# A change to a kernel

A Trainium2 kernel in raw Bass. Each change is traced through the code before it is run; then its result is given, and at the end why.

## The inputs

From the reference program:

~~~python
D_MODEL = 1024
BATCH = 1
SEQ = 1024
DEPTH = 2
GRID_W = 64
CTX_LEN = 256
HEAD_DIM = 64
ROPE_THETA = 10000.0
EPS = 1e-6
Q_BLOCK = 128
NEG_INF = -1e30
ATTN_SCALE = HEAD_DIM ** -0.5
A_HEADS = 8
A_KV_HEADS = 2
B_HEADS = 8
B_KV_HEADS = 2
B_WINDOW = 128
C_WIDTH = 512
C_CONV = 31
D_HEADS = 8
NA_KH = 8
NA_KW = 16
A_Q = A_HEADS * HEAD_DIM
A_KV = A_KV_HEADS * HEAD_DIM
B_Q = B_HEADS * HEAD_DIM
B_KV = B_KV_HEADS * HEAD_DIM
D_W = D_HEADS * HEAD_DIM
EVEN_WIDTHS = (A_Q, A_KV, A_KV, A_Q, B_Q, B_KV, B_KV, B_Q)
ODD_WIDTHS = (C_WIDTH, C_WIDTH, C_WIDTH, D_W, D_W, D_W, D_W)
EVEN_IN = sum(EVEN_WIDTHS)
ODD_IN = sum(ODD_WIDTHS)
EVEN_MIX = A_Q + B_Q
ODD_MIX = C_WIDTH + D_W
DEPTH_2 = 1
CHUNK = 64
N_MIXERS = 4
GLA_HEADS = 4
GLA_DK = (D_MODEL // 2) // GLA_HEADS
GLA_DV = D_MODEL // GLA_HEADS
GLA_GATE_RANK = 16
GLA_TAU = 16.0
GLA_IN = 2 * GLA_HEADS * GLA_DK + 2 * GLA_HEADS * GLA_DV + GLA_GATE_RANK
POOL_WINDOWS = (2, 4, 8, 16)
POOL_GROUPS = len(POOL_WINDOWS)
def setup_inputs(seed=0):
    out = dict(first_inputs(seed))
    for name, value in second_inputs(seed + 1).items():
        if name != "x":
            out[name + "_2"] = value
    return out
def setup_inputs(seed=0):
    import zlib
    import numpy as np
    out = dict(_drawn_inputs(seed))
    spreads = {}
    factors = {'mod_b': 3.976,
     'norm_g': 5.072,
     'a_q_gain': 8.0,
     'a_k_gain': 8.0,
     'b_sink': 8.0,
     'c_dw_b': 8.0,
     'c_ln_g': 7.54,
     'c_ln_b': 8.0,
     'd_rpb': 8.0,
     'ffn_norm_w_2': 4.266,
     'final_norm_w_2': 2.838,
     'gla_norm_w_2': 4.95,
     'ffn_conv_b_2': 4.321}
    for name, (base, spread) in spreads.items():
        noise = np.random.default_rng([zlib.crc32(name.encode()), seed]).standard_normal(out[name].shape)
        drawn = base * np.exp(spread * noise) if base else spread * noise
        out[name] = __import__('jax').numpy.asarray(drawn.astype(out[name].dtype))
    for name, factor in factors.items():
        out[name] = (out[name] * factor).astype(out[name].dtype)
    return out
~~~

## The kernel

This version passes the check below. Parts that the changes do not touch are left out, as marked.

~~~python
from contextlib import ExitStack
import concourse.bass as bass
from concourse import mybir
from concourse.alu_op_type import AluOpType as ALU
ACT = mybir.ActivationFunctionType
F32 = mybir.dt.float32
AX_X = mybir.AxisListType.X
P = 128
LAT, CTX, D = 1024, 256, 1024
TOK = LAT + CTX
KT = D // P
BANK = 512
# ... lines 13 to 15 left out
WSLOTS = 4
# ... lines 17 to 20 left out
GRID = 64
D_LOCAL = 10 * GRID
D_BASE = [min(max(2 * j - 4, 0), 6) for j in range(QT)]
D_CLASS = [0, 1, 2, 2, 2, 2, 3, 4]
MOD0 = 16
# ... lines 26 to 28 left out
GBASE, NW = {}, 0
for _n, _c in STREAM:
    GBASE[_n] = NW
    NW += _c
# ... lines 33 to 36 left out
for _n, _c in VEC:
    VOFF[_n] = NV
    NV += _c
RPB_ROWS, RPB_PAD = 20, 64
def RPB_AT(h, e):
    return RPB_PAD + (h * RPB_ROWS + e) * 31 + 15
# ... lines 43 to 49 stand in the diff
DOWN_H = 8
OD_WALL = [*range(8), *range(20, 24), *range(16, 20), *range(12, 16), *range(24, 28), *range(8, 12)]
def wall_tile(g):
    i, j = g - GBASE["od"], g - GBASE["evB"]
    if 0 <= j < len(EVB_ORDER):
        return GBASE["evB"] + EVB_WALL.index(EVB_ORDER[j])
    return GBASE["od"] + OD_WALL[i] if 0 <= i < len(OD_WALL) else g
def product_tiles():
    out = [("n0", "nrm", 0), ("mod0", "mod", 0)]
    for ph in ("evA", "evB"):
        for m in range(5):
            out.append((ph, "qk", m))
            if ph == "evA" and m >= 1:
                out.append((ph, "ssq", m - 1))
# ... lines 64 to 70 stand in the diff
    out += v[:2] + [("od", "lnm", 0)] + v[2:4] + [("od", "lnv", 0)] + v[4:]
    out += [("odO", "res", m) for m in range(2)]
    out += [("n2", "nrm", 0), ("n3", "nrm", 0)]
    out += [("gla", "glr", 0)]
    for m in range(4):
        out += [("gla", "z", m)] + [("gla", "v", 4 * m + i) for i in range(4)]
    out += [("glaO", "res", m) for m in range(2)]
# ... lines 78 to 80 left out
TILES = product_tiles()
TINDEX = {key: t for t, key in enumerate(TILES)}
EVB_ORDER = ["q0", "L0", "L1", "q1", "L2", "q2", "L3", "q3", "L4", "L5", "k", "L6", "v", "L7", "g0", "g1", "g2", "g3"]
EVB_WALL = ["q0", "q1", "q2", "q3", "k", "v", "g0", "L0", "L1", "g1", "L2", "L3", "g2", "L4", "L5", "g3", "L6", "L7"]
PARTS = [(k, c, n) for k in range(KT) for c, n in ((0, 512), (512, 512), (LAT, CTX))]
EARLY_PARTS = [x for x in PARTS if x[0] < 4 or x[1] == 0]
# ... lines 87 to 111 left out
def program(nc, wall, wdown, wglr, wgate2, vec, xl_in, xc_in, consts, ropes, bmask, dmask, rpb, out):
    with ExitStack() as ctx:
# ... lines 114 to 117 left out
        XL = sb("x_lat", [P, KT, LAT])
        XC = sb("x_ctx", [P, KT * CTX])
        XCv = XC[:, :].rearrange("p (k n) -> p k n", k=KT)
# ... lines 121 to 124 left out
        MOD = sb("modulation", [P, 2, 24, 2])
# ... lines 126 to 130 left out
        MODRAW = sb("modulation_raw", [P, 24, 2])
# ... lines 132 to 134 left out
        ps = ctx.enter_context(nc.psum_tensor("ps", [P, 8 * BANK], F32))
        def area(off, *shape):
            n = 1
            for x in shape:
                n *= x
            assert off + n <= ARENA, (off, n)
            v = A[:, off:off + n]
            if len(shape) == 2:
                v = v.rearrange("p (a b) -> p a b", a=shape[0])
            return v
        def vcol(name, i=0, n=1):
            return V[:, VOFF[name] + i:VOFF[name] + i + n]
        W = area(0, WSLOTS, KT * P).rearrange("p s (k m) -> p s k m", k=KT)
# ... lines 148 to 150 left out
        G = area(22016, KT, TOK)
# ... lines 152 to 209 left out
        GAIN23 = MODRAW[:, 0:4, :].rearrange("p a b -> p (a b)")
        UP_FIRST = [0, 6 * BANK]
        def pair_banks(q):
            if q < PAIR0["up"]:
                j = q - max(x for x in PAIR0.values() if x <= q) + (PAIR0["gla"] <= q < PAIR0["glaR"])
# ... lines 215 to 219 left out
        EV_IN = (H[:, 0:4, 0:512], H[:, 0:4, 512:LAT], H[:, 4:8, 0:512], H[:, 4:8, 512:LAT])
        EV_CTX = ps[:, 7 * BANK:8 * BANK]
        def ev_banks(j):
            return [ps[:, x * BANK:(x + 1) * BANK] for x in range(3 * j, 3 * j + 3)]
# ... lines 224 to 229 stand in the diff
            q -= PAIR0["od"]
            if q < 3:
                return "conv", U[:, q + 1, PAD:PAD + LAT], SG
            kind = ("dk", "dq", "cg", "dg")[(q - 3) // 2]
# ... lines 234 to 236 left out
        def r_step(p, product):
            n = 28 * p + 4 * product + 3
# ... lines 239 to 246 left out
        w_in = [sem(f"weights_in_slot{i}") for i in range(WSLOTS)]
        w_mod = sem("mod_weights_used")
# ... lines 249 to 251 left out
        ps_ready = sem("product_ready")
        ps_free = [sem(f"product_slot{i}_free") for i in range(2)]
# ... lines 254 to 257 left out
        x_in = [sem(f"residual_pair{i}_in") for i in range(KT // 2)]
# ... lines 259 to 268 left out
        late_mod_read = sem("late_modulation_sums_read")
        rows_in_sbuf = sem("modulation_rows_in_sbuf")
        x_done = sem("residual_written")
# ... lines 272 to 322 left out
        h_sums = sem("up_token_half_sums_ready")
        w_sums = sem("up_weight_sums_ready")
        d_ctx = sem("grid_context_keys_ready")
        u_c11 = sem("up_block11_parts_ready")
        u_u2 = sem("up_second_sum_ready")
        u_u3 = sem("up_third_sum_ready")
        u_c12 = sem("up_block12_parts_ready")
        c11_read = sem("up_block11_read")
        u_copied = sem("up_sums_copied")
        c2_read = sem("up_blocks21_22_read")
        x_added = sem("residual_first_block22_part_added")
        c12_read = sem("up_block12_read")
        def slot(t):
            return (t % 2) * SLOT
        def tile(ph, kind, i=0):
            t = TINDEX[(ph, kind, i)]
            return t, slot(t)
# ... lines 340 to 414 left out
        RES_T = [area(4096 + i * 2048, 2048).rearrange("p (k n) -> p k n", k=4) for i in range(4)]
# ... lines 416 to 441 left out
        TB, OB = 6 * BANK, 7 * BANK
# ... lines 443 to 447 left out
        def ring_of(g):
            i = g - GBASE["evO"]
            return g if i < 0 else g - 24 if i >= 32 else GBASE["evO"] + i // 4
# ... lines 451 to 453 left out
        def even_weight(ph, name):
            order = EVB_ORDER if ph == "evB" else [x for x in EVB_WALL if x[0] != "L"]
            return GBASE[ph] + order.index(name)
# ... lines 457 to 459 left out
        def late_weights(i):
            if i < 8:
                g = even_weight("evB", f"L{i}")
                return W[:, ring_of(g) % WSLOTS], (w_in[ring_of(g) % WSLOTS], 16 * (ring_of(g) // WSLOTS + 1))
            i -= 8
            return area(18560 + 1024 * (i % 3), KT, P), (late_in[i % 3], 16 * (i // 3 + 1))
        def weights_done(g):
            ph = next(n for n, c in STREAM if GBASE[n] <= g < GBASE[n] + c)
            i = g - GBASE[ph]
# ... lines 469 to 474 stand in the diff
                kind, m = name[0], int(name[1:] or 4)
                if kind == "L":
                    return late_t, m + 1
                if kind == "g":
                    return u_c12, PAIR0[ph] + m // 2 + 1
# ... lines 480 to 482 left out
            elif ph == "od" and 2 <= i < 24:
                return u_u2, PAIR0["od"] + i // 2
            elif ph == "od":
                key = (ph, "cgl" if i == 0 else "cv", 0) if i < 2 else (ph, "v", TOK // P - 1)
            elif ph == "gla" and (i < 4 or 12 <= i < 16):
                return u_u2, PAIR0["gla"] + (i // 2 if i < 4 else i // 2 - 4) + 1
# ... lines 489 to 503 left out
        def _(sp):
            for dst, src in ((V[:, :], vec), (CST[:, :], consts)):
                sp.dma_start(dst, src).then_inc(first_loads, 16)
            def load_weight(g):
                r = ring_of(g)
                if r >= WSLOTS:
                    s, v = weights_done(in_ring_at(r - WSLOTS))
                    sp.wait_ge(s, v)
                sp.dma_start(A[:, (r % WSLOTS) * 1024:(r % WSLOTS + 1) * 1024], wall[wall_tile(g)]).then_inc(w_in[r % WSLOTS], 16)
            for g in range(NW):
                if g == MOD0 + 2:
                    sp.dma_start(ROPE, ropes).then_inc(rope_in, 16)
                if g == GBASE["evO"]:
# ... lines 517 to 519 left out
                    for m in range(WSLOTS):
                        load_weight(g + 4 * m)
                    sp.wait_ge(soft["B"]["mixed"], 10)
                    for m in range(KT):
                        if m < KT // 2:
                            sp.dma_start(XCv[:, 2 * m:2 * m + 2, :], xc_in[:, 2 * m:2 * m + 2, :]).then_inc(x_in[m], 16)
                            sp.dma_start(XL[:, 2 * m:2 * m + 2, :], xl_in[:, 2 * m:2 * m + 2, :]).then_inc(x_in[m], 16)
                        for i in range(3 * m, 3 * m + 3):
                            if m:
# ... lines 529 to 536 stand in the diff
                        sp.dma_start(x_store[:, k:k + 2, :], XL[:, k:k + 2, :]).then_inc(x_saved, 16)
                if g == GBASE["odO"] + WSLOTS:
                    sp.wait_ge(x_saved, 16 * (KT // 2))
                    sp.wait_ge(d_mixed, QT)
                    for k in range(0, KT, 2):
                        sp.dma_start(XL[:, k:k + 2, :], x_store[:, k:k + 2, :]).then_inc(x_in[k // 2], 16)
                if g == GBASE["gla"] + 12:
                    sp.wait_ge(x_scaled, KT)
                    for k in range(0, KT, 2):
                        sp.dma_start(x_store[:, k:k + 2, :], XL[:, k:k + 2, :]).then_inc(x_saved, 16)
                if g == GBASE["glaO"] + 2:
                    sp.wait_ge(u_u3, PAIR0["glaR"] + 4)
                    sp.dma_start(XL[:, 0:2, :], x_store[:, 0:2, :]).then_inc(x_in[0], 16)
                if g == GBASE["glaO"] + 4:
                    for k in range(2, KT, 2):
                        sp.dma_start(XL[:, k:k + 2, :], x_store[:, k:k + 2, :]).then_inc(x_in[k // 2], 16)
                if not 0 <= g - GBASE["evO"] < 32:
                    load_weight(g)
                if g in FIRST_X:
                    k = 2 * FIRST_X.index(g)
                    sp.dma_start(XL[:, k:k + 2, :], xl_in[:, k:k + 2, :]).then_inc(x_in[k // 2], 16)
                    sp.dma_start(XCv[:, k:k + 2, :], xc_in[:, k:k + 2, :]).then_inc(x_in[k // 2], 16)
                if g in (GBASE["up"], GBASE["up"] + 1, GBASE["up"] + 2, GBASE["up"] + 3):
                    k = 2 * (g - GBASE["up"])
                    sp.wait_ge(x_done, X_BASE["n4"] + k + 2)
                    sp.dma_start(x_store[:, k:k + 2, :], XL[:, k:k + 2, :]).then_inc(x_saved, 16)
# ... lines 563 to 613 left out
        def _(pool):
            def gate_weight_sums(ph):
                for j in range(2):
                    q = PAIR0[ph] + j
                    a1, a2 = [W[:, ring_of(even_weight(ph, f"g{2 * j + x}")) % WSLOTS] for x in range(2)]
# ... lines 619 to 630 left out
                    pool.wait_ge(u_u2, q + 1)
                    pool.tensor_tensor(EV_S24, a1[:, 4:8, :], EV_S24, ALU.subtract).then_inc(w_sums, 1)
# ... lines 633 to 650 left out
                        one = total
                    pool.tensor_tensor(total, one, ring[n % len(ring)], ALU.add).then_inc(at["pooled"], 1)
            prob_sums(soft["A"])
            pool.wait_ge(soft["A"]["mixed"], 10)
# ... lines 655 to 660 stand in the diff
                s = cls % 2
                qt = D_CLASS.index(cls)
                if cls >= 2:
                    last = max(i for i in range(QT) if D_CLASS[i] == cls - 2)
# ... lines 665 to 669 left out
                if cls == 1:
                    pool.wait_ge(ps_ready, TINDEX[("od", "v", TOK // P - 1)] + 1)
# ... lines 672 to 688 left out
            for q in range(PAIR0["od"], PAIR0["od"] + OD_PAIRS):
# ... lines 690 to 692 left out
                a1, a2 = [W[:, ring_of(x) % WSLOTS] for x in (g1, g2)]
# ... lines 694 to 709 left out
            def output_weight_sums(ph):
                for q in range(PAIR0[ph], PAIR0[ph] + RES_PAIRS):
                    g = GBASE[ph] + 2 * (q - PAIR0[ph] + 1)
                    a1, a2 = W[:, ring_of(g + 1) % WSLOTS], W[:, ring_of(g) % WSLOTS]
# ... lines 714 to 735 left out
            for j in range(4):
                q, g = PAIR0["gla"] + j, GBASE["gla"] + KQ_WALL[j]
                a1, a2 = [W[:, ring_of(g + x) % WSLOTS] for x in range(2)]
# ... lines 739 to 755 left out
            for p in range(4):
                q, g = PAIR0["glaR"] + p, GBASE["gla"] + 16 + 2 * p
                a1, a2 = [W[:, ring_of(g + x) % WSLOTS] for x in range(2)]
# ... lines 759 to 771 left out
            for j in range(UP_PAIRS):
                q = PAIR0["up"] + j
                g = GBASE["up"] + 2 * (j + 1)
                a1, a2 = [W[:, ring_of(g + x) % WSLOTS] for x in range(2)]
# ... lines 776 to 811 left out
        def _(pe):
# ... lines 813 to 815 left out
            def wait_weight(g):
                pe.wait_ge(w_in[ring_of(g) % WSLOTS], 16 * (ring_of(g) // WSLOTS + 1))
            def product(key, g, rhs, chunks, k_ready=None):
                t, o = tile(*key)
                wait_weight(g)
                wait_slot(t)
                for k in range(KT):
                    if k_ready:
                        pe.wait_ge(*k_ready(k))
                    for c, n in chunks:
                        mm = pe.matmul(ps[:, o + c:o + c + n], W[:, ring_of(g) % WSLOTS, k, :], rhs(k, c, n),
                                       start=(k == 0), stop=(k == KT - 1))
                mm.then_inc(ps_ready, 1)
            def block_product(bank, weights, tokens, start):
                for k in range(4):
                    mm = pe.matmul(ps[:, bank * BANK:(bank + 1) * BANK], weights[:, k, :], tokens[:, k, :],
                                   start=(start and k == 0), stop=(k == 3), skip_group_check=True)
                return mm
            full = ((0, 512), (512, 512), (LAT, CTX))
# ... lines 835 to 891 left out
            def late_modulation(i0, n):
                if n_late[0]:
                    pe.wait_ge(late_mod_read, n_late[0])
                n_late[0] += 1
                for i in range(n):
                    pe.wait_ge(late_t, i0 + i + 1)
                    for a in range(2):
                        mm = pe.matmul(ps[:, TB + 4 * i + 2 * a:TB + 4 * i + 2 * a + 2],
                                       LATE_T[:, late_buffer(i0 + i), a * P:(a + 1) * P], ONES[:, 0:2], start=True, stop=True)
                    mm.then_inc(w_mod, 1)
            def product_part(key, g, rhs, at, part):
                t, o = tile(*key)
                k, c, n = part
                if at == 0:
                    wait_weight(g)
                    wait_slot(t)
                return pe.matmul(ps[:, o + c:o + c + n], W[:, ring_of(g) % WSLOTS, k, :], rhs(k, c, n),
                                 start=(k == 0), stop=(k == KT - 1), skip_group_check=True)
            def gate_pair(ph, j, between):
                q = PAIR0[ph] + j
                g1, g2 = [even_weight(ph, f"g{2 * j + x}") for x in range(2)]
                a1, a2 = [W[:, ring_of(g) % WSLOTS] for g in (g1, g2)]
                h11, _, h21, h22 = EV_IN
                bank0, bank1, bank2 = [3 * j + x for x in range(3)]
                b0, b1, b2 = ev_banks(j)
# ... lines 917 to 973 left out
            def output_pairs(ph, t_next):
# ... lines 975 to 980 left out
                q0 = PAIR0[ph]
                for q in range(q0, q0 + RES_PAIRS):
# ... lines 983 to 985 left out
                    a1, a2 = W[:, ring_of(g + 1) % WSLOTS], W[:, ring_of(g) % WSLOTS]
# ... lines 987 to 1010 left out
            def grid_attention(t_next):
# ... lines 1012 to 1014 left out
                def scores(u):
                    qt, j = divmod(u, HEADS // 2)
                    b0 = D_BASE[qt] * GRID
# ... lines 1018 to 1079 left out
            def soft_attention(ph, at, tail_part, tail_parts):
# ... lines 1081 to 1115 left out
                for i, (st, ahead) in enumerate(zip(at["plan"], at["plan"][1:] + [{}])):
# ... lines 1117 to 1133 left out
                    if "PV" in st:
# ... lines 1135 to 1141 left out
                        for kv in range(2):
                            for half in range(2):
# ... lines 1144 to 1146 left out
                                mm = pe.matmul(ps[r, o:o + 256], VE[:, kt, 64 * kv:64 * kv + 64], heads,
                                               start=(j == 0 and kv == 0), stop=(j == len(groups[g]["keys"]) - 1),
                                               skip_group_check=True)
# ... lines 1150 to 1176 left out
            def q_part(x):
                mm = product_part(("evB", "qk", 0), even_weight("evB", "q0"), hrow, x, PARTS[x])
                if x == len(PARTS) - 1:
                    mm.then_inc(ps_ready, 1)
            def grow(k, c, n):
                return G[:, k, c:c + n]
            def output_part(x):
# ... lines 1184 to 1186 left out
                product_part(("evO", "res", 1), GBASE["evO"] + 4, grow, x, EARLY_PARTS[x])
            even_half("evA", True)
            soft_attention("evA", soft["A"], q_part, len(PARTS))
            pe.wait_ge(soft["A"]["mixed"], 10)
# ... lines 1191 to 1206 stand in the diff
            for x, kind in enumerate(("cgl", "cv")):
                product(("od", kind, 0), g0 + x, hrow, lat, None if x else (lambda k: (h_ready, 8 + k + 1)))
            def od_last_part(q):
                pe.wait_ge(c2_read, 2 * q + 1)
                block_product(pair_banks(q)[2], OD_S[3], H[:, 4:8, 512:LAT], False).then_inc(u_c12, 1)
            for q in range(PAIR0["od"], PAIR0["od"] + OD_PAIRS):
# ... lines 1213 to 1217 left out
                a1, a2 = [W[:, ring_of(x) % WSLOTS] for x in (g1, g2)]
                b = pair_banks(q)
                if j == 1:
                    for s in range(2):
                        pe.wait_ge(ps_free[s], (TINDEX[("od", "v", 0)] + 1 - s) // 2)
                if j >= 2:
                    pe.wait_ge(c11_read, q - 1)
# ... lines 1225 to 1229 left out
                block_product(b[0], a1[:, 0:4, :], H[:, 0:4, 0:512], True).then_inc(u_c11, 1)
# ... lines 1231 to 1251 left out
                t, o = tile("od", "lnm")
# ... lines 1253 to 1259 left out
                t, o = tile("od", "lnv")
# ... lines 1261 to 1273 left out
                t, o = tile("od", "v", i)
# ... lines 1275 to 1301 left out
            def kq_product(j, between):
# ... lines 1303 to 1305 left out
                a1, a2 = [W[:, ring_of(g + x) % WSLOTS] for x in range(2)]
# ... lines 1307 to 1333 left out
                        o = tile("gla", "v", n + x)[1] + q * P
# ... lines 1335 to 1342 left out
            t, _ = tile("gla", "glr")
# ... lines 1344 to 1355 left out
            q0 = PAIR0["gla"]
# ... lines 1357 to 1361 left out
                t, o = tile("gla", "z", m)
# ... lines 1363 to 1377 left out
                    t, o = tile("gla", "v", n)
# ... lines 1379 to 1413 left out
            def r_quarter(bank, weights, tokens, k, start):
                return pe.matmul(bank, weights[:, k, :], tokens[:, k, :], start=(start and k == 0), stop=(k == 3),
                                 skip_group_check=True)
            def r_part(n):
                p, x = divmod(n, 28)
                product, k = divmod(x, 4)
                q, g = qr + p, g0 + 16 + 2 * p
                a1, a2 = [W[:, ring_of(g + x) % WSLOTS] for x in range(2)]
# ... lines 1422 to 1504 left out
                t, o = tile("glaO", "res", m)
# ... lines 1506 to 1541 left out
            for j in range(UP_PAIRS):
# ... lines 1543 to 1546 left out
                a1, a2 = [W[:, ring_of(g + x) % WSLOTS] for x in range(2)]
# ... lines 1548 to 1583 left out
            for p in range(KT // 2):
# ... lines 1585 to 1590 left out
                if p < 2:
                    pe.wait_ge(c12_read, q - 1)
                down_product(b[1], a12, d21, True, False)
                pe.wait_ge(u_copied, 3 * (q - 1))
                down_product(b[0], a11, d11, True, True).then_inc(u_c11, 1)
                pe.wait_ge(w_sums, 4 * q + 1)
                if p == 0:
                    pe.wait_ge(h_sums, h_done + 1)
                else:
                    pe.wait_ge(c12_read, q)
# ... lines 1601 to 1603 left out
                if p == 0:
                    pe.wait_ge(h_sums, h_done + 3)
                down_product(b[0], DOWN_S2, DOWN_T2, False, True).then_inc(u_u2, 1)
# ... lines 1607 to 1609 left out
                down_product(b[1], DOWN_R[0], rest[0], False, True)
                if p == 0:
                    pe.wait_ge(h_sums, h_done + 4)
                down_product(b[2], a22, DOWN_T4, True, False)
                down_product(b[2], DOWN_R[1], rest[0], False, True)
# ... lines 1615 to 1621 stand in the diff
                    pe.wait_ge(h_sums, h_done + 5)
                down_product(b[0], s3, DOWN_T3, False, True).then_inc(u_u3, 1)
                pe.wait_ge(c2_read, 2 * q + 1)
                pe.wait_ge(w_sums, 4 * q + 4)
                down_product(b[3], DOWN_S4, d22, False, False)
                down_product(b[3], DOWN_R[0], rest[1], False, True).then_inc(u_c12, 1)
            norm_sums("n5")
        @block.scalar
        def _(act):
# ... lines 1631 to 1635 left out
            def ready(ph, kind, i=0):
                t, o = tile(ph, kind, i)
                act.wait_ge(ps_ready, t + 1)
                return t, o
            used = [0]
            def squares(ph):
                for k in range(KT):
                    if ph in X_BASE:
                        act.wait_ge(x_done, X_BASE[ph] + k + 1)
                    if ph == "n0":
                        act.wait_ge(x_in[k // 2], 32)
# ... lines 1647 to 1677 left out
            def even_half(ph, first):
# ... lines 1679 to 1703 left out
                for j in range(2):
                    q = PAIR0[ph] + j
                    first_gate, second_gate = ev_gates(ph, j)
                    b0, b1, b2 = ev_banks(j)
# ... lines 1708 to 1844 left out
            t, _ = ready("gla", "glr")
# ... lines 1846 to 1851 left out
            def kq_parts(j):
                q = PAIR0["gla"] + j
                first, second = kq_pair(j)
                b0 = pair_banks(q)[0] * BANK
# ... lines 1856 to 1944 left out
            for j in range(UP_PAIRS):
                i, q = j + 1, PAIR0["up"] + j
                b0 = pair_banks(q)[0] * BANK
# ... lines 1948 to 1968 left out
        def _(dve):
# ... lines 1970 to 1984 left out
            def add_squares(ph, k):
                if k == 0 or (k == KT - 1 and ph != "n0"):
                    return
                w = TOK if ph in NORM_CTX else LAT
                dve.wait_ge(sq_ready, SQ_BASE[ph] + k + 1)
                if k >= 2:
                    dve.wait_ge(sq_used, SQU_BASE[ph] + k - 1)
                dve.tensor_tensor(NRS(ph)[:, 0:w], NRS(ph)[:, 0:w], NSQ(ph, k)[:, 0:w], ALU.add).then_inc(sq_used, 1)
                if ph == "n2":
                    dve.wait_ge(fsq_ready, k + 1)
                    if k >= 2:
                        dve.wait_ge(fsq_used, k - 1)
                    dve.tensor_tensor(NRS("n3"), NRS("n3"), NSQ("n3", k), ALU.add).then_inc(fsq_used, 1)
# ... lines 1998 to 2009 left out
            def input_sums(h11, h12, h21, h22, sums, done):
                for i in range(4):
                    input_sum(i, h11, h12, h21, h22, sums, done)
# ... lines 2013 to 2073 left out
            def kq_first_block_12(j):
                q = PAIR0["gla"] + j
                first = kq_pair(j)[0]
                b2 = pair_banks(q)[2] * BANK
# ... lines 2078 to 2080 left out
            def kq_sums(j):
                q = PAIR0["gla"] + j
                first, second = kq_pair(j)
                b0, b1, b2, b3 = [ps[:, x * BANK:(x + 1) * BANK] for x in pair_banks(q)]
# ... lines 2085 to 2108 left out
            def late_rows(i0, n):
                w = late_weights(i0)[0]
                if n == 3:
                    w = area(18560, 3, KT * P).rearrange("p t (k m) -> p t k m", k=KT)
                for i in range(i0, i0 + n):
                    s, v = late_weights(i)[1]
                    dve.wait_ge(s, v)
                    ahead = 3 if i < 11 else 6
                    if i >= ahead:
                        dve.wait_ge(w_mod, MOD0 + i - ahead + 1)
                for k in range(KT):
                    for a in range(2):
                        r = late_buffer(i0)
                        t = LATE_T[:, r, a * P:(a + 1) * P] if n == 1 else LATE_T[:, r:r + 3, a * P:(a + 1) * P]
                        x = w[:, k, :] if n == 1 else w[:, :, k, :]
                        if k == 0:
                            ins = dve.tensor_scalar(t, x, SC[:, k, a:a + 1], None, ALU.mult)
                        else:
                            dve.wait_ge(late_d, n_late_d[0] - 1)
                            ins = dve.scalar_tensor_tensor(t, x, SC[:, k, a:a + 1], t, ALU.mult, ALU.add)
                        n_late_d[0] += 1
                        ins.then_inc(late_d, 1)
                dve.wait_ge(late_d, n_late_d[0])
                dve.engine_nop().then_inc(late_t, n)
# ... lines 2133 to 2148 left out
            def even_half(ph, first):
# ... lines 2150 to 2176 left out
                for j in range(2):
                    q = PAIR0[ph] + j
                    first_gate, second_gate = ev_gates(ph, j)
                    b0, b1, b2 = ev_banks(j)
# ... lines 2181 to 2246 left out
            def soft_attention(at):
# ... lines 2248 to 2251 left out
                def subtract(n):
# ... lines 2253 to 2335 left out
            def residual_pairs(ph, gated, next_norm):
# ... lines 2337 to 2344 left out
                def finish_first(q):
                    m = 2 * (q - PAIR0[ph] + 1)
                    dve.wait_ge(u_c12, q + 1)
                    add_block(m + 1, BANK, pair_banks(q)[2], c12_read)
                    dve.wait_ge(c12_read, q + 1)
                    dve.engine_nop().then_inc(x_done, 1)
                    add_squares(next_norm, m)
                q0 = PAIR0[ph]
                for q in range(q0, q0 + RES_PAIRS):
                    m = 2 * (q - q0 + 1)
                    b = pair_banks(q)
                    if gated == 1:
                        dve.wait_ge(x_in[m // 2], 80)
                    if ph == "glaO":
                        dve.wait_ge(x_in[m // 2], 96)
                    dve.wait_ge(u_c11, q + 1)
                    add_block(m + 1, 0, b[0], u_copied)
                    dve.wait_ge(u_copied, 3 * q + 1)
                    add_block(m + 1, 0, b[1], c11_read)
                    if q > q0:
                        finish_first(q - 1)
                    dve.wait_ge(u_u2, q + 1)
                    add_block(m + 1, BANK, b[0], u_copied)
                    dve.wait_ge(u_u3, q + 1)
                    add_block(m, BANK, b[2], c2_read)
                    add_block(m, 0, b[3], c2_read)
                    dve.wait_ge(c2_read, 2 * q + 2)
# ... lines 2372 to 2386 stand in the diff
                    if gated == 1:
                        dve.wait_ge(x_in[m // 2], 80)
                    if ph == "glaO":
                        dve.wait_ge(x_in[m // 2], 96)
                    if gated is None:
                        dve.tensor_tensor(XL[:, m, :], ps[:, o:o + LAT], XL[:, m, :], ALU.add).then_inc(ps_free[t % 2], 1)
                    else:
                        if gated == 0:
                            dve.scalar_tensor_tensor(XCv[:, m, :], ps[:, o + LAT:o + TOK], MOD[:, 0, 16 + m, 1:2], XCv[:, m, :],
                                                     ALU.mult, ALU.add)
                        dve.scalar_tensor_tensor(XL[:, m, :], ps[:, o:o + LAT], MOD[:, gated, 16 + m, 0:1], XL[:, m, :],
                                                 ALU.mult, ALU.add).then_inc(ps_free[t % 2], 1)
                    dve.wait_ge(ps_free[t % 2], t // 2 + 1)
# ... lines 2400 to 2416 stand in the diff
            finish_mod(1, 24, MODRAW[:, :, :])
            norm("n1")
            dve.wait_ge(u_zero, 2)
            dve.wait_ge(x_saved, 16 * (KT // 2))
            dve.wait_ge(h_ready, 16)
            input_sums(H[:, 0:4, 0:512], H[:, 0:4, 512:LAT], H[:, 4:8, 0:512], H[:, 4:8, 512:LAT], (T1, T2, T3, T4), SUMS0["od"])
            t, o = ready("od", "cv")
            dve.wait_ge(sig_ready, 1)
            dve.tensor_tensor(U[:, 0, PAD:PAD + LAT], ps[:, o:o + LAT], SG, ALU.mult).then_inc(ps_free[t % 2], 1)
            dve.wait_ge(ps_free[t % 2], t // 2 + 1)
            dve.engine_nop().then_inc(u_done, 1)
            conv_at = [0]
            def conv_steps(n):
                for _ in range(n):
# ... lines 2431 to 2445 left out
            def od_first_block_12(q):
                kind, first, _ = od_pair(q)
                b2 = pair_banks(q)[2] * BANK
# ... lines 2449 to 2455 left out
            for q in range(PAIR0["od"], PAIR0["od"] + OD_PAIRS):
                j = q - PAIR0["od"]
                kind, first, second = od_pair(q)
                b0, b1, b2, b3 = [ps[:, x * BANK:(x + 1) * BANK] for x in pair_banks(q)]
# ... lines 2460 to 2620 left out
            for j in range(UP_PAIRS):
                i, q = j + 1, PAIR0["up"] + j
                b0, b1, b2, b3 = [ps[:, x * BANK:(x + 1) * BANK] for x in pair_banks(q)]
# ... lines 2624 to 2627 left out
                if j == UP_PAIRS - 1:
                    dve.tensor_tensor(DOWN_T1, d12, d11, ALU.subtract).then_inc(h_sums, 1)
                    dve.wait_ge(h_sums, h_done + 1)
                    dve.tensor_tensor(DOWN_T2[:, 0:4, :], d22[:, 0:4, :], DOWN_T1[:, 0:4, :], ALU.subtract).then_inc(h_sums, 1)
                dve.wait_ge(u_copied, 3 * q + 3)
                dve.tensor_tensor(C_SECOND[:, 512:1024], b2, C_SECOND[:, 0:512], ALU.add).then_inc(c2_read, 1)
# ... lines 2634 to 2636 left out
                dve.wait_ge(u_c12, q + 1)
                dve.wait_ge(u_copied, 3 * q + 2)
                dve.tensor_tensor(c[:, 512:1024], b2, c[:, 512:1024], ALU.add).then_inc(c12_read, 1)
                conv(2 * i, c, 2 * i + 2)
            gate_product(UP_T // 2 - 1)
            dve.tensor_tensor(DOWN_T2[:, 4:8, :], d22[:, 4:8, :], DOWN_T1[:, 4:8, :], ALU.subtract).then_inc(h_sums, 1)
            def add_half(tile_no, c, bank):
                x = XL[:, tile_no, c:c + BANK]
                return dve.tensor_tensor(x, ps[:, bank * BANK:(bank + 1) * BANK], x, ALU.add)
            def down_first_block_12(q):
                m = 2 * (q - PAIR0["down"])
                dve.wait_ge(u_c12, q + 1)
                dve.wait_ge(u_copied, 3 * q + 2)
                add_half(m + 1, BANK, down_banks(q)[3]).then_inc(c12_read, 1)
                dve.wait_ge(c12_read, q + 1)
                dve.wait_ge(c11_read, q + 1)
                dve.engine_nop().then_inc(x_done, 1)
# ... lines 2654 to 2660 stand in the diff
                dve.wait_ge(u_c11, q + 1)
                add_half(m + 1, 0, b[0]).then_inc(u_copied, 1)
                if p == 0:
                    dve.wait_ge(h_sums, h_done + 3)
                    dve.wait_ge(w_sums, 4 * q)
                    dve.tensor_tensor(DOWN_T4, d21, DOWN_T2, ALU.subtract).then_inc(h_sums, 1)
                    dve.tensor_tensor(DOWN_T3, d22, d12, ALU.subtract).then_inc(h_sums, 1)
                dve.wait_ge(u_u2, q + 1)
                add_half(m, BANK, b[3]).then_inc(c2_read, 1)
                add_half(m + 1, BANK, b[0]).then_inc(u_copied, 1)
                if p == KT // 2 - 1:
                    for k in range(KT - 2):
                        add_squares("n5", k)
                dve.wait_ge(u_u3, q + 1)
                dve.wait_ge(u_copied, 3 * q + 1)
                add_half(m + 1, 0, b[1]).then_inc(c11_read, 1)
                dve.wait_ge(c2_read, 2 * q + 1)
                add_half(m, BANK, b[0]).then_inc(x_added, 1)
                add_half(m, 0, b[0]).then_inc(u_copied, 1)
                dve.wait_ge(x_added, added + 1)
                add_half(m, BANK, b[4]).then_inc(x_added, 1)
                dve.wait_ge(u_copied, 3 * q + 3)
                add_half(m, 0, b[2]).then_inc(c2_read, 1)
                dve.wait_ge(x_added, added + 2)
# ... lines 2685 to 2689 left out
def kernel(**inputs):
# ... lines 2691 to 2707 left out
    od = tiles(x["od_w_in"][0])
    cv, cgl, cg, dq, dk, dv, dg = (od[4 * i:4 * i + 4] for i in range(7))
    gla = tiles(x["gla_w_in_2"][0][:, :3072])
# ... lines 2711 to 2769 left out
~~~

## The check

Each version is built for the chip and then run in the instruction-level simulator with its race detector on. The run must end, and the outputs must be finite and agree with the reference within bounds. A version can fail by a data race, a semaphore race, a deadlock, NaN or inf, wrong values, a read of memory that it has not written, or a refusal by the build. The simulator fills memory that was never written with NaN and refuses most reads of bytes that still belong to an earlier tile.

## Change 1, to the kernel above

~~~diff
--- before.py
+++ after.py
@@ -43,7 +43,7 @@
 OD_PAIRS, UP_PAIRS = 11, UP_T // 2 - 1
 RES_PAIRS = 3
 PAIR0, SUMS0, _q = {}, {}, 0
-for _i, (_n, _c) in enumerate([("evA", 2), ("evB", 2), ("od", OD_PAIRS), ("odO", RES_PAIRS), ("gla", 4), ("glaR", 4), ("glaO", RES_PAIRS),
+for _i, (_n, _c) in enumerate([("evA", 2), ("evB", 2), ("evO", 3), ("od", OD_PAIRS), ("odO", RES_PAIRS), ("gla", 4), ("glaR", 4), ("glaO", RES_PAIRS),
                                ("up", UP_PAIRS), ("down", 4)]):
     PAIR0[_n], SUMS0[_n] = _q, 4 * _i
     _q += _c
@@ -64,7 +64,7 @@
         out += [(ph, "v", i) for i in range(TOK // P)]
         if ph == "evA":
             out.append((ph, "ssq", 4))
-    out += [("evO", "res", m) for m in range(KT)]
+    out += [("evO", "res", m) for m in range(2)]
     out += [("n1", "nrm", 0)]
     out += [("od", "cgl", 0), ("od", "cv", 0)]
     v = [("od", "v", i) for i in range(TOK // P)]
@@ -224,6 +224,11 @@
         def ev_gates(ph, j):
             m = (0 if ph == "evA" else 4) + 2 * j
             return G[:, m, :], G[:, m + 1, :]
+        EVO_IN = (G[:, 0:4, 0:512], G[:, 0:4, 512:LAT], G[:, 4:8, 0:512], G[:, 4:8, 512:LAT])
+        EVO_S1, EVO_S24, EVO_S3 = [area(14336 + i * BANK, BANK).rearrange("p (k m) -> p k m", k=4) for i in range(3)]
+        def evo_banks(p):
+            b = tile("evO", "res", p % 2)[1] // BANK
+            return [b, b + 1, b + 2]
         def down_banks(q):
             return [5, 6, 7, 3, 4] if (q - PAIR0["down"]) % 2 else [0, 1, 2, 3, 4]
         def od_pair(q):
@@ -469,6 +474,8 @@
             if ph == "mod0":
                 return w_mod, i + 1
             if ph == "evO":
+                if i >= 8:
+                    return u_c12, PAIR0[ph] + (i - 8) // 8 + 1
                 return ps_ready, TINDEX[(ph, "res", i // 4)] + 1
             if ph in ("evA", "evB"):
                 name = EVB_ORDER[i] if ph == "evB" else [x for x in EVB_WALL if x[0] != "L"][i]
@@ -529,8 +536,8 @@
                                 sp.wait_ge(late_t, 8 + 3 * m)
                             sp.dma_start(late_weights(8 + i)[0], wall[g + 4 * m + 1 + i % 3].rearrange("p (k m) -> p k m", k=KT))\
                               .then_inc(late_in[i % 3], 16)
-                        if 1 <= m <= WSLOTS:
-                            load_weight(g + 4 * (m + 3))
+                        for x in {1: (4,), 2: (5,), 4: (6, 7)}.get(m, ()):
+                            load_weight(g + 4 * x)
                 if g == GBASE["od"] + 2:
                     sp.wait_ge(hn, 2 * KT)
                     for k in range(0, KT, 2):
@@ -655,6 +662,22 @@
             gate_weight_sums("evB")
             prob_sums(soft["B"])
             pool.wait_ge(soft["B"]["mixed"], 10)
+            for p in range(3):
+                q, g = PAIR0["evO"] + p, GBASE["evO"] + 8 * (p + 1)
+                a2, a1 = [W[:, ring_of(g + 4 * x) % WSLOTS] for x in range(2)]
+                for x in range(2):
+                    r = ring_of(g + 4 * x)
+                    pool.wait_ge(w_in[r % WSLOTS], 16 * (r // WSLOTS + 1))
+                if p:
+                    pool.wait_ge(u_c12, q)
+                pool.tensor_tensor(EVO_S1, a2[:, 0:4, :], a2[:, 4:8, :], ALU.add).then_inc(w_sums, 1)
+                pool.tensor_tensor(EVO_S3, a1[:, 0:4, :], a2[:, 0:4, :], ALU.subtract).then_inc(w_sums, 1)
+                pool.wait_ge(w_sums, 4 * q + 1)
+                pool.tensor_tensor(EVO_S24, EVO_S1, a1[:, 0:4, :], ALU.subtract).then_inc(w_sums, 1)
+                pool.wait_ge(w_sums, 4 * q + 3)
+                pool.wait_ge(u_u2, q + 1)
+                pool.tensor_tensor(EVO_S24, a1[:, 4:8, :], EVO_S24, ALU.subtract).then_inc(w_sums, 1)
+            pool.wait_ge(u_c12, PAIR0["evO"] + 3)
             pool.memset(U[:, :, 0:PAD], 0.0).then_inc(u_zero, 1)
             pool.memset(U[:, :, PAD + LAT:LAT + 2 * PAD], 0.0).then_inc(u_zero, 1)
             def bias(cls):
@@ -1191,16 +1214,52 @@
             even_half("evB", False)
             soft_attention("evB", soft["B"], output_part, len(EARLY_PARTS))
             pe.wait_ge(soft["B"]["mixed"], 10)
-            for m in range(KT):
-                if m == 1:
-                    late = [x for x in PARTS if x not in EARLY_PARTS]
-                    for x in late:
-                        mm = product_part(("evO", "res", 1), GBASE["evO"] + 4, grow, len(EARLY_PARTS), x)
-                    mm.then_inc(ps_ready, 1)
+            product(("evO", "res", 0), GBASE["evO"], grow, full)
+            late = [x for x in PARTS if x not in EARLY_PARTS]
+            for x in late:
+                mm = product_part(("evO", "res", 1), GBASE["evO"] + 4, grow, len(EARLY_PARTS), x)
+            mm.then_inc(ps_ready, 1)
+            late_modulation(8, 3)
+            o11, _, o21, o22 = EVO_IN
+            ot1, ot3, ot4 = RES_T[0], RES_T[2], RES_T[3]
+            ot2 = RES_T[1]
+            for p in range(3):
+                q, g = PAIR0["evO"] + p, GBASE["evO"] + 8 * (p + 1)
+                a2, a1 = [W[:, ring_of(g + 4 * x) % WSLOTS] for x in range(2)]
+                b0, b1, b2 = evo_banks(p)
+                wait_weight(g)
+                wait_weight(g + 4)
+                if p < 2:
+                    t = TINDEX[("evO", "res", p)]
+                    pe.wait_ge(ps_free[t % 2], t // 2 + 1)
                 else:
-                    product(("evO", "res", m), GBASE["evO"] + 4 * m, grow, full)
-                if m:
-                    late_modulation(5 + 3 * m, 3)
+                    pe.wait_ge(u_copied, 3 * (q - 1))
+                    pe.wait_ge(c2_read, 2 * (q - 1))
+                    pe.wait_ge(c12_read, q - 1)
+                block_product(b0, a1[:, 0:4, :], o11, True)
+                block_product(b1, a1[:, 4:8, :], o21, True).then_inc(u_c11, 1)
+                late_modulation(8 + 3 * (2 * p + 1), 3)
+                if p == 0:
+                    pe.wait_ge(h_sums, SUMS0["evO"] + 4)
+                pe.wait_ge(w_sums, 4 * q + 1)
+                block_product(b2, EVO_S1, ot1, True)
+                pe.wait_ge(u_copied, 3 * q + 1)
+                pe.wait_ge(w_sums, 4 * q + 3)
+                block_product(b0, EVO_S24, ot2, False).then_inc(u_u2, 1)
+                if p:
+                    pe.wait_ge(x_added, 2 * p)
+                for x, w in enumerate((a2, a1)):
+                    for k in range(KT):
+                        pe.matmul(EV_CTX[:, x * CTX:(x + 1) * CTX], w[:, k, :], G[:, k, LAT:TOK], start=(x == 0 and k == 0),
+                                  stop=(k == KT - 1), skip_group_check=True)
+                pe.wait_ge(u_copied, 3 * q + 2)
+                block_product(b0, EVO_S3, ot3, False)
+                pe.wait_ge(c11_read, q + 1)
+                block_product(b1, a2[:, 4:8, :], ot4, True).then_inc(u_u3, 1)
+                late_modulation(8 + 3 * (2 * p + 2), 3)
+                pe.wait_ge(c2_read, 2 * q + 1)
+                pe.wait_ge(w_sums, 4 * q + 4)
+                block_product(b2, EVO_S24, o22, False).then_inc(u_c12, 1)
             late_modulation(8 + 3 * (KT - 1), 3)
             norm_sums("n1")
             g0 = GBASE["od"]
@@ -1615,7 +1674,7 @@
                 if p == 0:
                     pe.wait_ge(u_copied, 3 * q)
                 else:
-                    pe.wait_ge(x_added, 2 * RES_PAIRS + 2 * p)
+                    pe.wait_ge(x_added, 6 + 2 * RES_PAIRS + 2 * p)
                 down_product(b[4], DOWN_R[1], rest[1], True, True)
                 pe.wait_ge(u_copied, 3 * q + 2)
                 if p == 0:
@@ -2372,15 +2431,66 @@
                     add_block(m, BANK, b[0], x_added)
                     add_block(m, 0, b[0], u_copied)
                     dve.wait_ge(u_copied, 3 * q + 3)
-                    dve.wait_ge(x_added, q - q0 + (RES_PAIRS if ph == "glaO" else 0) + 1)
+                    dve.wait_ge(x_added, 6 + q - q0 + (RES_PAIRS if ph == "glaO" else 0) + 1)
                     dve.engine_nop().then_inc(x_done, 1)
                     add_squares(next_norm, m - 1)
                 finish_first(q0 + RES_PAIRS - 1)
                 add_squares(next_norm, KT - 1)
+            def late_copy(m):
+                dve.wait_ge(w_mod, MOD0 + 8 + 3 * m + 3)
+                dve.tensor_copy(MODRAW[:, 3 * m:3 * m + 3, :],
+                                ps[:, TB:TB + 12].rearrange("p (m a d) -> p m a d", a=2, d=2)[:, :, :, 0])\
+                   .then_inc(late_mod_read, 1)
+            def even_output_pairs():
+                def add_gated(tile_no, c, bank):
+                    x = XL[:, tile_no, c:c + BANK]
+                    return dve.scalar_tensor_tensor(x, ps[:, bank * BANK:(bank + 1) * BANK], MOD[:, 0, 16 + tile_no, 0:1], x,
+                                                    ALU.mult, ALU.add)
+                def add_context(tile_no, x):
+                    xc = XCv[:, tile_no, :]
+                    return dve.scalar_tensor_tensor(xc, EV_CTX[:, x * CTX:(x + 1) * CTX], MOD[:, 0, 16 + tile_no, 1:2], xc,
+                                                    ALU.mult, ALU.add)
+                for p in range(3):
+                    q, m = PAIR0["evO"] + p, 2 * p + 2
+                    b0, b1, b2 = evo_banks(p)
+                    dve.wait_ge(x_in[m // 2], 64)
+                    dve.wait_ge(u_c11, q + 1)
+                    add_gated(m + 1, 0, b0).then_inc(u_copied, 1)
+                    dve.wait_ge(u_copied, 3 * q + 1)
+                    add_gated(m + 1, 0, b1).then_inc(c11_read, 1)
+                    late_rows(11 + 3 * m, 3)
+                    dve.wait_ge(u_u2, q + 1)
+                    add_gated(m, BANK, b2).then_inc(c2_read, 1)
+                    add_gated(m + 1, BANK, b0).then_inc(u_copied, 1)
+                    add_squares("n1", m - 1)
+                    if p:
+                        add_squares("n1", m - 2)
+                    dve.wait_ge(u_u3, q + 1)
+                    dve.wait_ge(c2_read, 2 * q + 1)
+                    add_gated(m, BANK, b0).then_inc(x_added, 1)
+                    add_gated(m, 0, b0).then_inc(u_copied, 1)
+                    dve.wait_ge(u_copied, 3 * q + 3)
+                    add_gated(m, 0, b1).then_inc(c2_read, 1)
+                    late_copy(m)
+                    if m < KT - 2:
+                        late_rows(14 + 3 * m, 3)
+                    dve.wait_ge(u_c12, q + 1)
+                    add_gated(m + 1, BANK, b2).then_inc(c12_read, 1)
+                    add_context(m, 0)
+                    add_context(m + 1, 1).then_inc(x_added, 1)
+                    dve.wait_ge(c2_read, 2 * q + 2)
+                    dve.wait_ge(c12_read, q + 1)
+                    dve.wait_ge(x_added, 2 * p + 2)
+                    dve.engine_nop().then_inc(x_done, 1)
+                    dve.engine_nop().then_inc(x_done, 1)
+                    late_copy(m + 1)
+                add_squares("n1", KT - 2)
+                add_squares("n1", KT - 1)
             def residual(ph, gated, next_norm):
                 if ph == "evO":
+                    input_sums(*EVO_IN, RES_T, SUMS0["evO"])
                     late_rows(8, 3)
-                for m in range(2 if ph in PAIR0 else KT):
+                for m in range(2):
                     t, o = ready(ph, "res", m)
                     if gated == 0:
                         dve.wait_ge(x_in[m // 2], 64)
@@ -2400,17 +2510,13 @@
                     dve.engine_nop().then_inc(x_done, 1)
                     if m:
                         add_squares(next_norm, m - 1)
-                    if ph == "evO" and m < KT - 1:
+                    if ph == "evO":
                         late_rows(11 + 3 * m, 3)
-                    if ph == "evO":
-                        dve.wait_ge(w_mod, MOD0 + 8 + 3 * m + 3)
-                        dve.tensor_copy(MODRAW[:, 3 * m:3 * m + 3, :],
-                                        ps[:, TB:TB + 12].rearrange("p (m a d) -> p m a d", a=2, d=2)[:, :, :, 0])\
-                           .then_inc(late_mod_read, 1)
-                if ph in PAIR0:
+                        late_copy(m)
+                if ph == "evO":
+                    even_output_pairs()
+                else:
                     residual_pairs(ph, gated, next_norm)
-                else:
-                    add_squares(next_norm, KT - 1)
             dve.wait_ge(late_mod_read, 4)
             residual("evO", 0, "n1")
             dve.wait_ge(late_mod_read, 4 + KT)
@@ -2654,7 +2760,7 @@
             for p in range(KT // 2):
                 q, m = PAIR0["down"] + p, 2 * p
                 b = down_banks(q)
-                added = 2 * RES_PAIRS + 2 * p
+                added = 6 + 2 * RES_PAIRS + 2 * p
                 if p:
                     down_first_block_12(q - 1)
                 dve.wait_ge(x_in[p], 112)
~~~

### Trace

1. The diff, hunk by hunk.
   - `PAIR0`/`SUMS0` gain `("evO", 3)`: `PAIR0["evO"]` = 4, `PAIR0["od"]` = 7, `SUMS0["evO"]` = 8, `SUMS0["od"]` = 12.
   - `TILES` keeps 2 evO tiles instead of 8.
   - New views `EVO_IN` on G, `EVO_S1/S24/S3` at arena 14336 to 15872, and `evo_banks`.
   - `weights_done` for evO with i >= 8 uses `u_c12`.
   - SP loads evO tiles 4, 5, 6 and 7 at m = 1, 2, 4, 4.
   - Pool gets weight sums for three pairs (`w_sums`).
   - PE gets block products and context products into `EV_CTX` (bank 7), with late modulation interleaved.
   - The `x_added` constants grow by 6 on PE and DVE.
   - DVE gets `late_copy`, `even_output_pairs` and `input_sums` into `RES_T`; `residual` loops over 2 tiles.

2. Tile parity. Six tiles go, three per slot, so `t % 2` of later tiles is unchanged and each slot's `ps_free` total falls by 3. `t // 2` falls by 3 as well, so the waits agree.

3. Pair semaphores, per evO pair.
   - DVE increments `u_copied` 3 times, `c11_read` once, `c2_read` twice, `c12_read` once. PE increments `u_c11`, `u_u2`, `u_u3`, `u_c12` once each, and Pool `w_sums` 4 times.
   - With q = 4, 5, 6 these match the formulas, and od starts at q = 7.
   - `x_added` rises by 2 per pair, 6 in all, which is the added constant. PE waits for 2 and 4 at p = 1 and 2 before rewriting bank 7. This closes.

4. Weight ring. `ring_of` gives i//4, so evO tile n lies in ring `GBASE + n`.
   - Pair p reads `g + 8(p+1)` as a2 (tile 2p+2) and the next tile as a1. Tiles 2 and 3 are in the initial load.
   - Tile 4 waits for product 0 and tile 5 for product 1. Tiles 6 and 7 wait for `u_c12` >= 5, which is pair 0.
   - Could SP's wait at m = 4 starve DVE? SP first loads late rows 20 to 22, then blocks on pair 0. DVE in pair 0 needs rows 17 to 19 and 20 to 22, all issued by then. No cycle here.

5. Late modulation. PE takes rows 8, then 11 and 14 (p=0), 17 and 20 (p=1), 23 and 26 (p=2), then 29.
   - DVE forms rows 8, 11, 14, 17, 20, 23, 26, 29 and copies 0 to 7.
   - `late_rows(17,3)` needs `w_mod` >= MOD0+14, which the PE call with row 11 supplies after `u_c11`. `late_copy(2)` needs MOD0+17, supplied by PE's row 14 call, issued before its `u_c12` product. This order is consistent.

6. PSUM accumulation. `b0` is started once and takes EVO_S24 and EVO_S3 without start.
   - `b1` starts again after `c11_read`. `b2` starts with EVO_S1 and takes the last product after `c2_read >= 2q+1`.
   - In `EV_CTX` only x=0, k=0 has start. The Trainium skill's PSUM page says that clears the whole bank's bits, so the second 256 columns overwrite first and then add. Exactly 512 fp32 fill one bank. Sound.

7. Does the algebra give block results? `b0` takes a11 with G11, then the S24 and S3 terms. `b1` takes a12 with G21 and adds into m+1's first half, as block 11 needs. The same `b0` is added at three stages as in `residual_pairs`. The exact signs of `RES_T` lie in unprinted lines of `input_sum`.

8. Is G ready for `input_sums(*EVO_IN, RES_T, ...)` on DVE? It stands before `late_rows(8,3)`, whose data SP loads after `mixed` 10. The only printed wait in front is `dve.wait_ge(late_mod_read, 4)`. The end of DVE's `soft_attention` is left out, so this remains open.

9. Norm squares. `add_squares` contains `if k >= 2: dve.wait_ge(sq_used, SQU_BASE[ph] + k - 1)` and then an add with `.then_inc(sq_used, 1)`. For k = 0 it returns without increment. In the ordinary order k=1 makes base+1, k=2 waits for base+1 and makes base+2, and k=3 waits for base+2.
   - The first two residual trips: m=0 adds nothing, and m=1 calls k=0, which returns.
   - Pair p=0 (m=2): `add_squares("n1", m - 1)` is k=1. `sq_used` = base+1. The `if p:` line is skipped.
   - Pair p=1 (m=4): the first call is `m - 1` = 3, and only afterwards `m - 2` = 2. The k=3 call waits for base+2.
   - Pair p=2 would call 5 and then 4, with the same inversion.

10. Can anything else lift `sq_used` to base+2?
    - The k=2 add follows the k=3 wait on the same DVE stream, so it cannot run first.
    - The wait protects the read of `NRS` after the preceding add, so its count is exactly that of the earlier adds. Another engine's increment would spoil that guard in the passing code.
    - A `SQU_BASE` one too low would likewise remove that guard. The printed formula therefore fixes the count at base+1 against a need of base+2.
    - `sq_ready` >= base+4 is no obstacle: after pair 0 `x_done` has reached 4.

11. Consequence at p=1. DVE stops after `add_gated(m + 1, BANK, b0)` of q = 5.
    - Its later `u_copied` for block 21, `x_added` and `late_copy` never come. PE issues its `u_u3` product and then stops at late modulation or a later wait. Pool waits for `u_c12`, and ACT for `x_done` 5.
    - SP also ends up waiting for `late_t`.

12. Remaining places. The n1 product slot has a `ps_free` wait already met, but its squares need `x_done` 7 and 8, which follow the waits on `c2_read`, `c12_read` and `x_added`. Pool's memset of U follows the last `u_c12`.

13. Weighing. The unprinted guard of step 8 could be a race, but the printed lines do not show one. The inverted calls in step 9 stop DVE on every schedule in evO's second pair, so a hang is forecast.

Verdict before the run: it deadlocks (chance of passing: 4 in 100).

### Result

The version deadlocked.

~~~text
DeadlockException: Deadlock detected!
simulate(): machine quiescent with 9 timeline(s) still parked — deadlock:
  Core 0: DVE waits for PE, PE waits for DVE.
  Core 0: DVE is stuck at I-13241 (TensorTensor, kernel.py:2051): squares_summed (Sem145) is 8 and must be >= 9. PE I-5260 (Matmult, kernel.py:1324) would add 1, but comes 535 instructions after I-4612, where PE is stuck; 25 more instructions would add to it.
  Core 0: PE is stuck at I-4612 (EventSemaphore, just before kernel.py:922): late_modulation_sums_read (Sem141) is 8 and must be >= 9. DVE I-13252 (TensorCopy, kernel.py:2441) would add 1, but comes 7 instructions after I-13241, where DVE is stuck; 3 more instructions would add to it.
  Core 0: ACT is stuck at I-10434 (EventSemaphore, just before kernel.py:1710): residual_written (Sem143) is 4 and must be >= 5. DVE I-13298 (ISA, kernel.py:2484) would add 1, but comes 33 instructions after I-13241, where DVE is stuck; 27 more instructions would add to it.
  Core 0: PL is stuck at I-927 (TensorTensor, kernel.py:679): up_second_sum_ready (Sem199) is 6 and must be >= 7. PE I-4631 (Matmult, kernel.py:854) would add 1, but comes 15 instructions after I-4612, where PE is stuck; 50 more instructions would add to it.
  Core 0: SP is stuck at I-215 (DMACopy, kernel.py:537): late_mod_rows_summe
~~~

## Trying a fix

Step 9 found it. DVE's stuck squares_summed wait, 8 against 9, is the k = 3 wait of pair p = 1, with the k = 2 add queued behind it. PE's missing late_modulation_sums_read 9 is late_copy(4), seven DVE instructions later. The printed message ends within SP's line.

~~~diff
--- before.py
+++ after.py
@@ -2463,7 +2463,7 @@
                     add_gated(m, BANK, b2).then_inc(c2_read, 1)
                     add_gated(m + 1, BANK, b0).then_inc(u_copied, 1)
-                    add_squares("n1", m - 1)
                     if p:
                         add_squares("n1", m - 2)
+                    add_squares("n1", m - 1)
                     dve.wait_ge(u_u3, q + 1)
                     dve.wait_ge(c2_read, 2 * q + 1)
~~~

The adds now run as k = 1, then 2 and 3, then 4 and 5, then 6, so each sq_used wait counts only earlier adds. Pair p needs x_done 2p + 2, which the previous pair supplies. No count or space changes. The late copies and row loads also close through pair 2. The risk is a fault that only pair 2 or the later od phase shows, through left-out lines; a pass is likely. Chance of passing: 87 in 100.

The patched version passed the check.

The run confirms that the swap alone closes the deadlock and that nothing behind it fails the check; the patched version was not run on a chip. It cures the fault: no wait is added, and no part of the change is given up. "which the previous pair supplies" is false for pair 0: the two `residual` trips supply its `x_done` of 2.

## Why change 1 failed

`add_squares` counts on being called in rising k: from k = 2 on, its wait asks for exactly the adds of the lower indices, and one in-order DVE stream makes them all. The rule follows from the code. Before the change, `residual` called `m - 1` once per rising m, which kept that order. A chip would hang too: the Trainium skill gives the Vector engine a strict FIFO queue, and the count is unreachable.

The trace in hindsight. The forecast of a deadlock was right, by the real cause; steps 9 and 10 decided it.

Step 10 is false in "Another engine's increment would spoil that guard in the passing code": the message shows a PE Matmult that increments `squares_summed`. That increment comes behind PE's stop, so the finding stands.

Step 11 is false in "Pool waits for `u_c12`": Pool had passed `u_c12` >= 6 and waits for `u_u2` >= 7, in pair 2.

Steps 7 and 8 rested on left-out lines. The deadlock does not settle them; the patched version's pass does, for the checker only.

To carry over. When a helper waits on a running count derived from its index, list the indices in the order the new schedule calls it, for the first trips, and check that each awaited count can be reached without an increment that stands behind the wait on the same in-order queue.
